# A change to a kernel

A Trainium2 kernel in Tile. Each change is traced through the code before it is run; then its result is given, and at the end why.

## The inputs

From the reference program:

~~~python
D_MODEL = 1024
BATCH = 1
SEQ = 512
DEPTH = 1
DEC_BATCH = 8
DEC_SEQ = 4
PAST_LEN = 512
PAGE_SIZE = 128
D_MIX = D_MODEL
H_ATT = 4
ATT_DQ = 64
ATT_KDIM = 2 * ATT_DQ
ATT_DV = D_MIX // 2 // H_ATT
H_ML = 4
ML_DH = D_MIX // 2 // H_ML
FFN_DIM = 2816
NUM_BUCKETS = 32
MAX_DISTANCE = 128
Q_BLOCK = 128
MLSTM_CHUNK = 64
EPS = 1e-6
D_IN = H_ATT * (2 * ATT_KDIM + ATT_DV) + 4 * H_ML * ML_DH + 2 * H_ML
kernel_name = 'hymba_diffattn_mlstm_macaron_step'
_drawn_inputs = setup_inputs
def setup_inputs(seed: int = 0) -> dict:
    key = jax.random.key(seed)
    ks = jax.random.split(key, 24)
    n_pages = PAST_LEN // PAGE_SIZE
    n_used = DEC_BATCH * n_pages
    n_phys = n_used + n_used // 4
    def nrm(k, shape, s):
        return jax.random.normal(k, shape, jnp.float32) * s
    x_prompt = nrm(ks[0], (BATCH, SEQ, D_MODEL), 1.0)
    x_sample = nrm(ks[1], (DEC_BATCH, DEC_SEQ, D_MODEL), 1.0)
    cache_k = nrm(ks[2], (DEPTH, n_phys, PAGE_SIZE, H_ATT, ATT_KDIM), 1.0)
    cache_v = nrm(ks[3], (DEPTH, n_phys, PAGE_SIZE, H_ATT, ATT_DV), 1.0)
    state_C = nrm(ks[4], (DEPTH, DEC_BATCH, H_ML, ML_DH, ML_DH), 0.1)
    state_n = nrm(ks[5], (DEPTH, DEC_BATCH, H_ML, ML_DH), 0.1)
    state_m = nrm(ks[6], (DEPTH, DEC_BATCH, H_ML), 1.0)
    page_table = jax.random.permutation(ks[7], n_phys)[:n_used].reshape(DEC_BATCH, n_pages).astype(jnp.int32)
    rel_bias = nrm(ks[8], (NUM_BUCKETS, H_ATT), 0.5)
    norm_gains = 1.0 + nrm(ks[9], (DEPTH, 6, D_MODEL), 0.05)
    ffn_w_gate = nrm(ks[10], (DEPTH, 2, D_MODEL, FFN_DIM), D_MODEL ** -0.5)
    ffn_w_up = nrm(ks[11], (DEPTH, 2, D_MODEL, FFN_DIM), D_MODEL ** -0.5)
    ffn_w_down = nrm(ks[12], (DEPTH, 2, FFN_DIM, D_MODEL), FFN_DIM ** -0.5)
    w_in = nrm(ks[13], (DEPTH, D_MODEL, D_IN), D_MODEL ** -0.5)
    b_i = nrm(ks[14], (DEPTH, 1, H_ML), 0.1)
    b_f = jnp.linspace(3.0, 6.0, H_ML, dtype=jnp.float32)[None, None, :] + nrm(ks[15], (DEPTH, 1, H_ML), 0.1)
    b_gates = jnp.concatenate([b_i, b_f], axis=1)
    lam_q = nrm(ks[16], (DEPTH, 2, ATT_DQ), 0.1)
    lam_k = nrm(ks[17], (DEPTH, 2, ATT_DQ), 0.1)
    attn_norm = 1.0 + nrm(ks[18], (DEPTH, ATT_DV), 0.05)
    mlstm_norm = 1.0 + nrm(ks[19], (DEPTH, ML_DH), 0.05)
    w_out = nrm(ks[20], (DEPTH, D_MIX, D_MODEL), D_MIX ** -0.5)
    return {'x_prompt': x_prompt, 'x_sample': x_sample, 'cache_k': cache_k, 'cache_v': cache_v,
            'state_C': state_C, 'state_n': state_n, 'state_m': state_m, 'page_table': page_table,
            'rel_bias': rel_bias, 'norm_gains': norm_gains, 'ffn_w_gate': ffn_w_gate, 'ffn_w_up': ffn_w_up,
            'ffn_w_down': ffn_w_down, 'w_in': w_in, 'b_gates': b_gates, 'lam_q': lam_q, 'lam_k': lam_k,
            'attn_norm': attn_norm, 'mlstm_norm': mlstm_norm, 'w_out': w_out}
def setup_inputs(seed=0):
    import zlib
    import numpy as np
    out = dict(_drawn_inputs(seed))
    spreads = {}
    factors = {'lam_q': 8.0, 'lam_k': 15.978, 'mlstm_norm': 2.971, 'attn_norm': 3.76}
    for name, (base, spread) in spreads.items():
        noise = np.random.default_rng([zlib.crc32(name.encode()), seed]).standard_normal(out[name].shape)
        drawn = base * np.exp(spread * noise) if base else spread * noise
        out[name] = __import__('jax').numpy.asarray(drawn.astype(out[name].dtype))
    for name, factor in factors.items():
        out[name] = (out[name] * factor).astype(out[name].dtype)
    return out
~~~

## The kernel

This version passes the check below. Parts that the changes do not touch are left out, as marked.

~~~python
import math
from contextlib import ExitStack
import numpy as np
import concourse.bass as bass
import concourse.tile as tile
from concourse import mybir
from concourse.bass import IndirectOffsetOnAxis
F32 = mybir.dt.float32
F32R = mybir.dt.float32r
I32 = mybir.dt.int32
AF = mybir.ActivationFunctionType
ALU = mybir.AluOpType
# ... lines 13 to 19 left out
T = SEQ + NS
HA = T // 2
# ... lines 22 to 30 left out
KT = D // 128
KF = FFN // 128
BAND = slice(128 - NS, 128)
WK = 4
PLAIN = 4
KEEP = 16
OWN = KF - KEEP
KH = KEEP // 2
# ... lines 39 to 77 left out
def _constants():
# ... lines 79 to 89 left out
    hh = np.arange(H)
    mix.add("dmask", (ch[:, None] == hh[None, :]) & cv[:, None])
# ... lines 92 to 107 left out
    su.add("delta", np.repeat(hh[:, None] == hh[None, :], NS, axis=1))
# ... lines 109 to 147 left out
    while gens:
        gens = [g for g in gens if next(g, StopIteration) is not StopIteration]
class _Halves:
    def __init__(self, *tiles):
        self.tiles = tiles
    def __getitem__(self, key):
        p, k, *c = key
        if isinstance(k, slice):
            a, b = k.indices(KT)[:2]
            assert a // WK == (b - 1) // WK
            k, i = slice(a % WK, a % WK + b - a), a // WK
        else:
            k, i = k % WK, k // WK
        return self.tiles[i][(p, k, *c)]
class _Builder:
    def __init__(self, tc, ins, outs, ctx):
        self.tc = tc
        self.nc = tc.nc
        self.i = ins
        self.o = outs
        self.ctx = ctx
        self.cb, self.cm, self.cs = _constants()
    def cols(self, half):
        return slice(0, HA) if half == 0 else slice(HA, T)
    def hw(self, half):
        return HA if half == 0 else HB
    def load_raw(self, src, cols):
        nk = src.shape[1]
        t = self.raw.tile([128, 8, 256], F32, name="raw")
        self.nc.sync.dma_start(out=t[:, 0:nk, 0:cols], in_=src)
        return t
    def split(self, raw, nk, c0, pool=None, step=WK, into=None, r0=0):
        wh, wl = into or self.w_tiles(pool)
        w = []
        for k0 in range(0, nk, step):
            n = min(step, nk - k0)
            r = slice(r0 + k0, r0 + k0 + n)
            self.parts(raw[:, k0:k0 + n, c0:c0 + 128], wh[:, r], wl[:, r])
            w += [(wh[:, k, :], wl[:, k, :]) for k in range(r.start, r.stop)]
        return w
    def parts(self, src, high, low):
        self.nc.scalar.copy(out=high, in_=src)
        self.nc.vector.tensor_tensor(out=low, in0=src, in1=high.bitcast(F32), op=ALU.subtract)
    def w_tiles(self, pool=None):
        return [(pool or self.wt).tile([128, KT, 128], F32R, name=name) for name in ("wh", "wl")]
    def mm3(self, ps, w, xh, xl, k0, first, last):
        nc = self.nc
        for k, (wh, wl) in enumerate(w):
            st = first and k == 0
            sp = k0 + k == last - 1
            nc.tensor.matmul(ps, lhsT=wh, rhs=xh(k0 + k), start=st, stop=False)
            nc.tensor.matmul(ps, lhsT=wh, rhs=xl(k0 + k), start=False, stop=False)
            self.last_mm = nc.tensor.matmul(ps, lhsT=wl, rhs=xh(k0 + k), start=False, stop=sp).ins
            yield
    def mmh(self, ps, w, hs, half):
        hh, hl = hs[half][:2]
        return self.mm3(ps, w, lambda k: hh[:, k, :], lambda k: hl[:, k, :], 0, True, KT)
    def acc_tile(self, half):
        return self.acc.tile([128, 512], F32, name="acc")[:, 0:self.hw(half)]
    def smp_tile(self, half):
        return self.smp.tile([128, 512], F32, name="smp")[:, 0:self.hw(half)]
    def ps_tile(self):
        return self.aux.tile([128, 512], F32, name="aux")
    def table(self):
        self.tc.keep_in_program_order(self.nc.scalar.preload_act_table_set("natural_log_exp_and_others"))
    def rstd_act(self, src, dim, out):
        nc = self.nc
        n = out.shape[0]
        nc.scalar.activation(out=out, in_=src, func=AF.Ln, scale=1.0 / dim, bias=self.eps[0:n, 0:1])
        nc.scalar.activation(out=out, in_=out, func=AF.Exp, scale=-0.5)
    def rstd(self, ss, n, out):
        ps = self.ps_tile()
        self.nc.tensor.matmul(ps[:, 0:n], lhsT=self.ones, rhs=ss, start=True, stop=True)
        self.rstd_act(ps[:, 0:n], D, out)
    def h_tiles(self, half, ffn=False):
        n = self.hw(half)
        pool, name = (self.ha, "ha") if ffn else (self.h8, "h8")
        return [pool.tile([128, KT, HA], F32R, name=name)[:, :, 0:n] for _ in range(2)]
    def h_high(self, half, k, gi, hh, xk=None):
        xk = self.X[:, k, self.cols(half)] if xk is None else xk
        self.nc.scalar.activation(out=hh[:, k, :], in_=xk, func=AF.Copy, scale=self.gain[:, gi * KT + k:gi * KT + k + 1])
    def h_low(self, half, k, gi, hh, hl, xk=None):
        xk = self.X[:, k, self.cols(half)] if xk is None else xk
        self.nc.vector.scalar_tensor_tensor(out=hl[:, k, :], in0=xk, scalar=self.gain[:, gi * KT + k:gi * KT + k + 1],
                                            in1=hh[:, k, :].bitcast(F32), op0=ALU.mult, op1=ALU.subtract)
    def h_sums(self, hs, half, adder=None):
        nc = self.nc
        n = self.hw(half)
        ss = self.tmp.tile([128, HA], F32, name="ssp%d" % half, bufs=1)[:, 0:n]
        for k in range(KT):
            if k == 0:
                sq = ss
            elif adder and half:
                sq = self.tmp.tile([128, HA], F32, name="sqe", bufs=4)[:, 0:n]
            else:
                sq = self.tmp.tile([128, HA], F32, name="sq", bufs=3)[:, 0:n]
            nc.scalar.activation(out=sq, in_=self.X[:, k, self.cols(half)], func=AF.Square)
            if k:
                eng = adder if adder and (half == 0 or k < 5) else nc.vector
                eng.tensor_tensor(out=ss, in0=ss, in1=sq, op=ALU.add)
            yield
        hs[half] = (*hs[half][:2], ss, None)
    def rs(self, hs, half):
        hh, hl, ss, r = hs[half]
        if r is None:
            if hs[1 - half][3] is None:
                self.r = self.rp.tile([128, T], F32, name="r")
            r = self.r[:, self.cols(half)]
            self.rstd(ss, self.hw(half), r)
            hs[half] = (hh, hl, ss, r)
        return r
    def post_tiles(self, pool, name):
        self.yt = [pool.tile([128, KT, HA], F32, name=name)[:, :, 0:self.hw(half)] for half in range(2)]
        self.ssp = [self.tmp.tile([128, HA], F32, name="ssp%d" % half, bufs=1)[:, 0:self.hw(half)] for half in range(2)]
    def post_evac(self, ps, m, half, gi, first, add=False, minus=False):
        nc = self.nc
        if add:
            y = self.yt[half][:, m, :]
            nc.vector.tensor_tensor(out=y, in0=ps, in1=y, op=ALU.add)
            ps = y
        g = (self.minus if minus else self.gain)[:, gi * KT + m:gi * KT + m + 1]
        ss = self.ssp[half]
        sq = ss if first else self.tmp.tile([128, HA], F32, name="sqe", bufs=4)[:, 0:self.hw(half)]
        nc.scalar.activation(out=sq, in_=ps, func=AF.Square)
        if not first:
            nc.vector.tensor_tensor(out=ss, in0=ss, in1=sq, op=ALU.add)
        self.last_evac = nc.scalar.activation(out=self.yt[half][:, m, :], in_=ps, func=AF.Copy, scale=g).ins
    def bridge_rstd(self, half):
        r = self.tmp.tile([128, HA], F32, name="rpost", bufs=1)[:, 0:self.hw(half)]
        self.rstd(self.ssp[half], self.hw(half), r)
        return r
    def bridge(self, half, r, gi, hs):
        nc = self.nc
        yt = self.yt[half]
        n = self.hw(half)
        hh, hl = self.h_tiles(half, gi == 4)
        for k in range(0, KT + 2, 2):
            if k < KT:
                xk = self.X[:, k:k + 2, self.cols(half)]
                yk = yt[:, k:k + 2, :]
                nc.vector.tensor_tensor(out=yk, in0=yk, in1=r.unsqueeze(1).to_broadcast([128, 2, n]), op=ALU.mult)
                nc.vector.tensor_tensor(out=xk, in0=xk, in1=yk, op=ALU.add)
                for kk in (k, k + 1):
                    self.h_high(half, kk, gi, hh)
            if k:
                for kk in (k - 2, k - 1):
                    self.h_low(half, kk, gi, hh, hl)
            if k < KT:
                yield
        hs[half] = (hh, hl)
        _run(self.h_sums(hs, half))
        yield
    def ffn_views(self, li):
        return [self.i[n][0, li].rearrange("(k p) m -> p k m", p=128)
                for n in ("ffn_w_gate", "ffn_w_up", "ffn_w_down")]
    def ffn_first(self, li, between=None, lead=None):
        raws = lead or [self.raw.tile([128, 8, 256], F32, name="raw") for _ in range(2)]
        for sub in range(2):
            cs = slice(sub * 128, sub * 128 + 128)
            n = WK if sub == 0 and between else KT
            for k0 in range(0, KT, n):
                for t, w in zip(raws, self.ffn_views(li)):
                    if lead is not None and sub == k0 == 0 and t is raws[0]:
                        continue
                    self.nc.sync.dma_start(out=t[:, k0:k0 + n, cs], in_=w[:, k0:k0 + n, cs])
                    if between and sub and t is raws[0]:
                        between()
        return raws
    def ffn_weights(self, li, first=None, skip=0):
        wg, wu, _ = self.ffn_views(li)
        for mc in range(PLAIN // 2):
            cs = slice(mc * 256, mc * 256 + 256)
            if mc == 0:
                rg, ru = first or self.ffn_first(li)
            else:
                rg = self.load_raw(wg[:, :, cs], 256)
                ru = self.h8.tile([128, 8, 256], F32, name="h8")
                self.nc.sync.dma_start(out=ru, in_=wu[:, :, cs])
            for sub in range(2):
                for r in (rg, ru):
                    if skip:
                        skip -= 1
                    else:
                        yield self.split(r, KT, sub * 128, step=KT)
    def u_tiles(self, li, ctx):
        return ctx.enter_context(self.tc.tile_pool(name="u%d" % li, bufs=1))
    def right_parts(self, gi, place, pool):
        nc = self.nc
        n = place[:, 0:KT]
        def scaled(k0):
            for k in range(k0, k0 + WK):
                nc.vector.scalar_tensor_tensor(out=n[:, k, :], in0=self.X[:, k, :],
                                               scalar=self.minus[:, gi * KT + k:gi * KT + k + 1], in1=self.r,
                                               op0=ALU.mult, op1=ALU.mult)
        scaled(0)
        yield
        h8 = self.h8, "h8"
        places = {p: [(pool, "t")] if p in (1, 5, 6) else [h8] for p in PRODUCTS}
        quarters = [tuple(n[:, k:k + WK, c:c + HALF] for k in (0, WK) for c in (0, HALF))]
        making = self.factors(places, quarters, PRODUCTS)
        for _ in range(2):
            next(making)
            yield
        scaled(WK)
        yield from making
    def factors(self, places, ns, order):
        nc = self.nc
        self.t = t = {p: [] for p in order}
        def less(out, x, y):
            nc.vector.tensor_tensor(out=out, in0=x, in1=y, op=ALU.subtract)
        def neither(out, x, y):
            nc.vector.scalar_tensor_tensor(out=out, in0=x, scalar=-1.0, in1=y, op0=ALU.mult, op1=ALU.subtract)
        for p in order:
            for i, (n11, n12, n21, n22) in enumerate(ns):
                if p == 5:
                    less(n11, n11, n12)
                elif p == 6:
                    neither(n11, n22, n11)
                elif p == 7:
                    less(n12, n22, n12)
                elif p == 4:
                    neither(n21, n21, n11)
                pool, name = places[p][i]
                x = pool.tile([128, 2, WK, HALF], F32R, name=name)
                t[p].append(x)
                self.parts({1: n11, 5: n11, 6: n11, 2: n21, 7: n12, 3: n22, 4: n21}[p], x[:, 0], x[:, 1])
                yield
    def seven(self, ps, p, w, cs=slice(0, 128), first=False, last=False):
        nc = self.nc
        wh, wl = w
        n = WK * len(self.t[p])
        for k in range(n):
            high, low = (self.t[p][k // WK][:, a, k % WK, :] for a in range(2))
# ... lines 381 to 383 left out
            nc.tensor.matmul(ps, lhsT=wh[:, k, cs], rhs=low, start=False, stop=False, skip_group_check=True)
            self.last_mm = nc.tensor.matmul(ps, lhsT=wl[:, k, cs], rhs=high, start=False, stop=sp,
                                            skip_group_check=True).ins
# ... lines 387 to 445 left out
    def ffn(self, li, hs, ws, gpre, gpost, finish, before=None, u=None, lead=None, done=None):
# ... lines 447 to 451 left out
        with ExitStack() as ctx:
            own = u if u is not None else self.u_tiles(li, ctx)
# ... lines 454 to 525 left out
            factors = ctx.enter_context(tc.tile_pool(name="t%d" % li, bufs=3))
            place = own.tile([128, 2 * OWN, T], F32, name="u")
# ... lines 528 to 531 left out
            def raws(m):
                if m == PLAIN:
                    g = place[:, KT:2 * OWN].rearrange("p k t -> p (k t)")[:, 0:2048].rearrange("p (k m) -> p k m", k=KT)
                else:
                    g = self.raw.tile([128, 8, 256], F32, name="raw")
# ... lines 537 to 567 left out
            def put(m, uu):
                i = 2 * (m - KEEP)
                if i == 0:
                    self.own = own.tile([128, 2 * OWN, T], F32R, name="u")
                s = self.own[:, i:i + 4].rearrange("p (a b) t -> p a b t", a=2)
# ... lines 573 to 576 left out
            self.down(li, ns, rows, factors, ctx.enter_context(tc.tile_pool(name="late%d" % li, bufs=2)), xd, gpost,
                      finish)
    def down(self, li, ns, rows, factors, late, xd, gpost, finish):
        nc, tc = self.nc, self.tc
        wd = self.ffn_views(li)[2]
        t, h8 = (factors, "t"), (self.h8, "h8")
        self.table()
        self.post_tiles(self.h8, "h8")
# ... lines 585 to 592 left out
        def raw(a, up, n=KH, pool=None):
            ts = []
            for j in range(2):
                x = pool(j) if pool else self.raw.tile([128, 8, 256], F32, name="raw")
                nc.sync.dma_start(out=x[:, 0:n], in_=rows_of(a, j, up, n))
                ts.append(x)
            return ts
        def more(ts, j, a, up):
            nc.gpsimd.dma_start(out=ts[j], in_=rows_of(a, j, up), accum_op=ALU.add)
        def parted(ts, i, n=KH):
            w = self.w_tiles()
            self.parts(ts[i // 2][:, 0:n, i % 2 * 128:i % 2 * 128 + 128], *(x[:, 0:n] for x in w))
            return w
        def plain(ps, w, half, k0, n, first, last):
            sl = halves[half]
            wh, wl = w
            for k in range(k0, k0 + n):
                h, low = (x[:, sl] for x in rows[KEEP + k])
                nc.tensor.matmul(ps, lhsT=wh[:, k, :], rhs=h, start=first and k == k0, stop=False, skip_group_check=True)
                nc.tensor.matmul(ps, lhsT=wh[:, k, :], rhs=low, start=False, stop=False, skip_group_check=True)
                self.last_mm = nc.tensor.matmul(ps, lhsT=wl[:, k, :], rhs=h, start=False,
                                                stop=last and k == k0 + n - 1, skip_group_check=True).ins
        u = raw(2, 1, OWN)
        g0 = raw(0, 0, KH, lambda j: self.x_tile(j, (128, KH, 256)))
        sums = raw(0, 1, KH, lambda j: late.tile([128, KH, 256], F32, name="late%d" % li))
        for j in range(2):
            more(sums, j, 1, 1)
        lead = [(i, 1, [0, 1]) for i in range(4)] + [(i, 0, [0]) for i in range(4)]
        held = []
        def close():
            i, up, hs, w, ps = held.pop(0)
            for half, p in zip(hs, ps):
                plain(p, w, half, OWN - 2, 2, False, True)
                nc.scalar.activation(out=y[half][:, 4 * up + i, :], in_=p, func=AF.Copy, scale=-1.0 if up else 1.0)
        for i, up, hs in lead:
            if i == 0 and not up:
                u = raw(2, 0, OWN)
            w = parted(u, i, OWN)
            ps = [self.ps_tile()[:, 0:HALF] if (i + half) % 2 else self.acc_tile(0) for half in hs]
            for half, p in zip(hs, ps):
                plain(p, w, half, 0, OWN - 2, True, False)
            held.append((i, up, hs, w, ps))
            if len(held) > 1:
                close()
            if i < 2 and up:
                _take(making, 2)
        close()
        g1 = raw(1, 0)
        a = []
        left = {5: sums, 1: g0, 6: sums, 2: g1, 7: g0}
        for p in DOWN:
            if p == 7:
                u1 = raw(1, 1)
                left[4] = u1
            for i in range(4):
                w = parted(left[p], i)
                if p == 1:
                    a.append(self.acc_tile(0) if i < 3 else self.smp_tile(0))
                ps = self.ps_tile()[:, 0:HALF] if p in (5, 2) else a[i]
                if i % 2 and p in (5, 6):
                    more(sums, i // 2, p - 5, 0)
                if i % 2 and p == 6:
                    more(g0, i // 2, 0, 1)
                self.seven(ps, p, w, first=p in (5, 1, 2), last=p in (5, 2, 4))
                m0, m1 = y[0][:, i, :], y[1][:, i, :]
                if p == 5:
                    nc.scalar.copy(out=m1, in_=ps)
                    x = y[1][:, 4 + i, :]
                    nc.vector.tensor_tensor(out=x, in0=ps, in1=x, op=ALU.add)
                elif p == 1:
                    nc.vector.tensor_tensor(out=m0, in0=ps, in1=m0, op=ALU.add)
                elif p == 6:
                    nc.vector.tensor_tensor(out=m1, in0=ps, in1=m1, op=ALU.add)
                elif p == 2:
                    self.post_evac(ps, i, 0, gpost, i == 0, add=True)
                elif p == 7:
                    self.post_evac(ps, 4 + i, 1, gpost, i == 0, add=True, minus=True)
                else:
                    self.post_evac(ps, 4 + i, 0, gpost, False, add=True, minus=True)
                if p != 5 and i < 2:
                    next(making)
            if p == 7:
                self.X = _Halves(self.x_tile(0), self.x_tile(1))
                for k in range(0, KT, WK):
                    nc.gpsimd.dma_start(out=self.X[:, k:k + WK], in_=xd[:, k:k + WK])
        _run(making)
        u = raw(2, 0, OWN, None if li else lambda j: self.ha.tile([128, OWN, 256], F32, name="ha"))
        next(finish)
        for i in range(4):
            w = parted(sums, i)
            ps = self.acc_tile(1)
            self.seven(ps, 3, w, first=True)
            _take(finish, A_STEPS * i // 3 - A_STEPS * max(0, i - 1) // 3)
            plain(ps, parted(u, i, OWN), 1, 0, OWN, False, True)
            self.post_evac(ps, i, 1, gpost, False, add=True)
        next(finish)
    def next_h(self, gi, weights, take):
        hs = [None, None]
        ws = (weights, [])
        def steps():
            r = self.bridge_rstd(0)
            yield
            yield from self.bridge(0, r, gi, hs)
            ws[1].append(next(weights))
            with self.tc.issue_after(self.last_evac):
                ws[1].extend(next(weights) for _ in range(take - 1))
            yield
            with self.tc.issue_after(self.last_mm):
                r = self.bridge_rstd(1)
            _run(self.bridge(1, r, gi, hs))
            yield
        return hs, ws, steps()
    def memory(self):
        nc, tc, ec = self.nc, self.tc, self.ctx.enter_context
        self.per = ec(tc.tile_pool(name="per", bufs=1))
        self.h8 = ec(tc.tile_pool(name="h8", bufs=4))
        self.raw = ec(tc.tile_pool(name="raw", bufs=2))
        self.wt = ec(tc.tile_pool(name="wt", bufs=3))
        self.tmp = ec(tc.tile_pool(name="tmp", bufs=2))
        self.rp = ec(tc.tile_pool(name="rp", bufs=1))
        self.acc = ec(tc.tile_pool(name="accp", bufs=3, space=PSUM))
        self.aux = ec(tc.tile_pool(name="auxp", bufs=3, space=PSUM))
        self.smp = ec(tc.tile_pool(name="smpp", bufs=2, space=PSUM))
        per = self.per
        self.xp = ec(tc.tile_pool(name="xp", bufs=1))
        self.X = _Halves(self.x_tile(0), self.x_tile(1))
        self.base = per.tile([128, self.cb.w], F32, name="base")
        self.ident = self.base[:, 0:128]
        self.gain = per.tile([128, 48], F32, name="gain")
        self.minus = per.tile([128, 48], F32, name="minus")
        self.ones = per.tile([128, 128], F32, name="ones")
        nc.vector.memset(self.ones, 1.0)
        self.eps = per.tile([128, 1], F32, name="eps")
        nc.vector.memset(self.eps, EPS)
    def x_tile(self, i, shape=(128, WK, T), dtype=F32):
        return self.xp.tile(list(shape), dtype, name="X%d" % i)
    def setup(self):
        nc = self.nc
        order = self.tc.manual_schedule(engines={mybir.EngineType.PE})
        order.__enter__()
        self.table()
        xp = self.i["x_prompt"][0]
        xs = self.i["x_sample"].rearrange("b t d -> (b t) d")
        early = self.tc.tile_pool(name="early", bufs=1)
        pool = early.__enter__()
        xt = pool.tile([128, 6, D], F32, name="xt")
        gt = pool.tile([48, 128], F32, name="gt")
        nc.scalar.dma_start(out=self.base, in_=self.i["c_base"])
        nc.scalar.dma_start(out=gt, in_=self.i["norm_gains"][0].rearrange("g (k p) -> (g k) p", p=128))
        raws = [self.raw.tile([128, 8, 256], F32, name="raw") for _ in range(2)]
        nc.scalar.dma_start(out=raws[0][:, 0:WK, 0:128], in_=self.ffn_views(0)[0][:, 0:WK, 0:128])
        for kk in range(2):
            cs = slice(kk * 512, kk * 512 + 512)
            for b, (t0, n) in enumerate(BLOCKS[0]):
                nc.sync.dma_start(out=xt[0:n, b, cs], in_=xp[t0:t0 + n, cs])
        def second():
            for b, (t0, n) in enumerate(BLOCKS[1]):
                n0 = max(0, min(t0 + n, SEQ) - t0)
                if n0:
                    nc.sync.dma_start(out=xt[0:n0, 3 + b, :], in_=xp[t0:t0 + n0, :])
                if n0 < n:
                    nc.sync.dma_start(out=xt[n0:n, 3 + b, :], in_=xs[t0 + n0 - SEQ:t0 + n - SEQ, :])
        first = self.ffn_first(0, second, raws)
        gp = self.smp.tile([128, 512], F32, name="smp")
        for _ in range(WARM):
            nc.tensor.matmul(gp[:, 0:128], lhsT=self.ones, rhs=self.ones, start=True, stop=True)
        gp = self.ps_tile()
        nc.tensor.transpose(gp[:, 0:48], gt, self.ident[0:48, 0:48])
        nc.vector.tensor_copy(out=self.gain, in_=gp[:, 0:48])
        for gi in (1, 5):
            s = self.gain[:, gi * KT:(gi + 1) * KT]
            nc.vector.tensor_scalar_mul(s, s, 0.5)
        nc.gpsimd.tensor_scalar_mul(self.minus, self.gain, -1.0)
        hs = [self.h_tiles(half, True) for half in range(2)]
        xps = {}
        def turn(half, k):
            c0 = half * HA
# ... lines 770 to 774 left out
        def parts(half, k):
            hh, hl = hs[half][:2]
            self.h_high(half, k, 0, hh, xps[half, k])
            self.h_low(half, k, 0, hh, hl, xps[half, k])
# ... lines 779 to 781 left out
        def sums(*halves):
            _run(*(squares[half] for half in halves))
        w = [[], [], []]
        ps = self.acc_tile(0), self.smp_tile(0), self.smp_tile(0)
        products = [self.mmh(*a, hs, 0) for a in zip(ps, w)]
        parted = {}
        def split(a, k0):
            if a not in parted:
                parted[a] = self.w_tiles()
            w[a].extend(self.split(first[a % 2][:, k0:], WK, a // 2 * 128, into=parted[a], r0=k0))
        def step(a, n):
            _take(products[a], n)
        jobs = {"t": turn, "h": parts, "w": split, "m": step, "s": sums, "q": lambda a: next(squares[a]),
# ... lines 795 to 811 left out
        ps = self.ps_tile()
# ... lines 813 to 860 left out
        ps = self.ps_tile()
# ... lines 862 to 873 left out
    def bias_new(self, mp):
# ... lines 875 to 878 left out
        for g in range(2):
            self.nc.vector.tensor_tensor(out=self.sbnew[:, g, :].rearrange("p (b t) -> p b t", b=NB), in0=nm[:, g],
                                         in1=self.shift[:, 128:128 + NT].unsqueeze(1).to_broadcast([128, NB, NT]), op=ALU.add)
# ... lines 882 to 885 left out
        raw = self.rp.tile([128, 8, 8], F32, name="raw_gates")
        nc.sync.dma_start(out=raw, in_=win[:, :, 28 * 128:28 * 128 + 8])
        w = []
        wh = self.wt.tile([128, KT, 128], F32R, name="wh")
# ... lines 890 to 898 left out
    def mm_gates(self, ps, w, hs, half):
        nc = self.nc
        hh, hl = hs[half][:2]
        for k, (high, both) in enumerate(w):
            for i in range(2) if k == 0 else (1, 0):
                if i == 0:
                    nc.tensor.matmul(ps[0:100], lhsT=both, rhs=hh[:, k, :], start=k == 0, stop=k == KT - 1)
                else:
                    nc.tensor.matmul(ps[0:36], lhsT=high, rhs=hl[:, k, :], start=False, stop=False)
# ... lines 908 to 910 left out
    def gates(self, mp, gk, ig, lf):
# ... lines 912 to 924 left out
        nc.vector.scalar_tensor_tensor(out=lf, in0=lf, scalar=0.0, in1=e, op0=ALU.min, op1=ALU.subtract)
# ... lines 926 to 949 left out
        nc.vector.tensor_tensor(out=row_r, in0=b, in1=m, op=ALU.subtract)
        nc.vector.tensor_copy(out=w[:, 0:128], in_=row_r[:, 0:128])
        nc.vector.tensor_tensor(out=w[:, 128:512].rearrange("h (c t) -> h c t", c=3),
                                in0=row_r[:, 128:512].rearrange("h (c t) -> h c t", c=3),
                                in1=m[:, 0:384].rearrange("h (c t) -> h c t", c=3)[:, :, 127:128].to_broadcast([H, 3, 128]),
                                op=ALU.add)
        nc.vector.tensor_tensor(out=w[:, S].rearrange("h (b t) -> h b t", b=NB),
                                in0=row_r[:, S].rearrange("h (b t) -> h b t", b=NB),
                                in1=m0.unsqueeze(2).to_broadcast([H, NB, NT]), op=ALU.add)
# ... lines 959 to 961 left out
        nc.vector.tensor_tensor(out=ce[0:4], in0=ig, in1=b, op=ALU.subtract)
# ... lines 963 to 965 left out
        for a, row in enumerate((row_r, w)):
            nc.scalar.copy(out=self.rw[0:4, a, :], in_=row[:, 0:SEQ])
            nc.vector.tensor_tensor(out=self.rw[32:36, a, :], in0=row[:, 0:SEQ], in1=self.rw[0:4, a, :].bitcast(F32),
                                    op=ALU.subtract)
# ... lines 970 to 974 left out
        ps = self.ps_tile()
# ... lines 976 to 989 left out
        for a, row in enumerate((row_r[:, S], w[:, S])):
            nc.vector.tensor_tensor(out=ex[:, a], in0=dl, in1=row.unsqueeze(1).to_broadcast([H, H, NS]), op=ALU.mult)
# ... lines 992 to 998 left out
        ps = self.ps_tile()
# ... lines 1000 to 1006 left out
        nc.vector.tensor_tensor(out=ds, in0=ps[0:NS, 0:128].rearrange("p (h t) -> p h t", h=H),
                                in1=cs.unsqueeze(2).to_broadcast([NS, H, NS]), op=ALU.add)
        nc.vector.tensor_tensor(out=ds, in0=ds, in1=self.scv("mask32").unsqueeze(1).to_broadcast([NS, H, NS]), op=ALU.add)
# ... lines 1010 to 1013 left out
        nc.vector.tensor_tensor(out=wl_, in0=ds, in1=self.scv("lastm").unsqueeze(1).to_broadcast([NS, H, NS]), op=ALU.mult)
# ... lines 1015 to 1018 left out
        ps = self.ps_tile()
# ... lines 1020 to 1026 left out
        ps = self.acc_tile(half)
# ... lines 1028 to 1037 left out
        for half in range(2):
# ... lines 1039 to 1042 left out
        ps = self.ps_tile()
# ... lines 1044 to 1048 left out
        ps = self.ps_tile()
# ... lines 1050 to 1074 left out
    def key_parts(self, k):
        nc = self.nc
        self.ks = [self.pg.tile([128, 528], F32R, name="cs", bufs=2)[:, 0:SEQ] for _ in range(2)]
        for c, kc in enumerate(self.ks):
            own, other = self.comp(c)
            nc.scalar.copy(out=kc[own], in_=k[own, 0:SEQ])
            nc.vector.tensor_tensor(out=kc[other], in0=k[own, 0:SEQ], in1=kc[own].bitcast(F32), op=ALU.subtract)
    def query_parts(self, q):
        nc = self.nc
        self.qt = qt = self.pg.tile([128, 4, 128], F32R, name="vb", bufs=1)
        for c in range(2):
            own, other = self.comp(c)
            for rows in (own, other):
                nc.scalar.copy(out=qt[rows, c, :], in_=q[own])
            for rows in (own, other):
                nc.vector.tensor_tensor(out=qt[rows, 2 + c, :], in0=q[own], in1=qt[own, c, :].bitcast(F32),
                                        op=ALU.subtract)
    def attn_block(self, h, qb, q, k, vt):
# ... lines 1093 to 1101 left out
        for c in range(2):
# ... lines 1103 to 1109 left out
            if f:
                nc.vector.tensor_tensor_reduce(L[:, 0:f], ps[:, 0:f], strip[:, 0:1].to_broadcast([128, f]), 1.0, -3.0e38,
# ... lines 1112 to 1128 left out
        ps = self.ps_tile()
# ... lines 1130 to 1144 left out
    def attn_samples(self):
# ... lines 1146 to 1158 left out
        for g in range(2):
# ... lines 1160 to 1207 left out
            nc.vector.tensor_tensor_reduce(Ls[:, 0:f], lg[:, 0:f], self.sbias[:, 0:1].to_broadcast([128, f]), 1.0, -3.0e38,
# ... lines 1209 to 1271 left out
    def ml_head(self, h, q, k, v):
# ... lines 1273 to 1280 left out
        nc.vector.tensor_tensor(out=E, in0=br.rearrange("p (c t) -> p c t", c=4),
                                in1=self.mcv("tri").unsqueeze(1).to_broadcast([128, 4, 128]), op=ALU.add)
# ... lines 1283 to 1294 left out
        ps = self.ps_tile()
# ... lines 1296 to 1335 left out
    def ml_state(self):
        nc = self.nc
        sC = self.i["state_C"][0]
        for h in range(H):
            for q2 in range(2):
                C = self.pg.tile([128, 4, 132], F32, name="cs", bufs=2)
                nc.gpsimd.dma_start(out=C[:, :, 0:128], in_=sC[4 * q2:4 * q2 + 4, h].rearrange("b d e -> d b e"))
                nc.gpsimd.tensor_copy(out=C[:, :, 128:130],
                                      in_=self.ncol[:, 16 * q2:16 * q2 + 16].rearrange("p (b h) -> p b h", h=H)[:, :, h:h + 1].to_broadcast([128, 4, 2]))
                yield C
    def ml_sample_head(self, h):
# ... lines 1347 to 1353 left out
        ps = self.ps_tile()
# ... lines 1355 to 1366 left out
        nc.vector.tensor_tensor(out=kr[b1], in0=ks, in1=kr[b0].bitcast(F32), op=ALU.subtract)
        for b in (b0, b1):
            nc.scalar.copy(out=vr[b], in_=vs[:, 0:128])
        nc.vector.tensor_tensor(out=vr[b2], in0=vs[:, 0:128], in1=vr[b0].bitcast(F32), op=ALU.subtract)
# ... lines 1371 to 1391 left out
        for q2 in range(2):
            C = ahead[q2]
            vb = self.pg.tile([128, 4, 128], F32R, name="vb", bufs=1)
            nc.vector.tensor_tensor(out=vb, in0=vr.bitcast(F32).unsqueeze(1).to_broadcast([128, 4, 128]),
                                    in1=maskb[:, 4 * q2:4 * q2 + 4].unsqueeze(2).to_broadcast([128, 4, 128]), op=ALU.mult)
# ... lines 1397 to 1404 left out
        ps = self.ps_tile()
# ... lines 1406 to 1415 left out
        ps = self.ps_tile()
# ... lines 1417 to 1428 left out
        ps = self.acc_tile(half)
# ... lines 1430 to 1444 left out
    def mix(self, hs, ws, gpost, finish, before):
# ... lines 1446 to 1460 left out
        with ExitStack() as ctx:
            ec = ctx.enter_context
# ... lines 1463 to 1471 left out
            def run(g, steps=1, marks=()):
                for _ in g:
                    with ExitStack() as after:
                        for ins in marks:
                            after.enter_context(tc.issue_after(ins))
# ... lines 1477 to 1480 left out
            with gkp as gk:
# ... lines 1482 to 1487 left out
                def gate_rows(ps, half):
                    r, sl = self.rs(hs, half), self.cols(half)
                    low = self.tmp.tile([128, HA], F32, name="sqe", bufs=4)[0:36, 0:self.hw(half)]
                    nc.scalar.copy(out=low, in_=ps[64:100])
                    nc.vector.tensor_tensor(out=low, in0=ps[0:36], in1=low, op=ALU.add)
                    nc.vector.tensor_tensor(out=ig[:, sl], in0=low[0:4], in1=r[0:4, :], op=ALU.mult)
                    nc.vector.tensor_tensor(out=lf[:, sl], in0=low[32:36], in1=r[32:36, :], op=ALU.mult)
# ... lines 1495 to 1514 left out
                run(project((v, None), *((aq[h], asc) for h in range(1, 1 + NQ))), 2, (self.last_mm, mark.ins))
# ... lines 1516 to 1583 left out
            def mixed(half):
                a, b = self.h_tiles(half)
                for k in range(KT):
                    y = self.X[:, k, self.cols(half)]
                    nc.scalar.copy(out=a[:, k, :], in_=y)
                    nc.vector.tensor_tensor(out=b[:, k, :], in0=y, in1=a[:, k, :].bitcast(F32), op=ALU.subtract)
# ... lines 1590 to 1615 left out
        self.ha = self.ctx.enter_context(tc.tile_pool(name="ha1", bufs=4))
        with tc.tile_pool(name="wt2", bufs=KT - KEPT) as pool:
# ... lines 1618 to 1628 left out
    def final(self):
# ... lines 1630 to 1637 left out
        def plain(t0, n, x, kk):
            ps = self.ps_tile()
            for k in range(4):
                nc.tensor.transpose(ps[0:n, k * 128:k * 128 + 128], self.X[:, kk * 4 + k, t0:t0 + n], self.ident)
            nc.scalar.copy(out=x[0:n, kk * 512:kk * 512 + 512], in_=ps[0:n, :])
        def before():
            for t0, n, x in blocks[1]:
                for kk in range(2):
                    plain(t0, n, x, kk)
        def turn(i, kk, last):
# ... lines 1648 to 1650 left out
            elif i == 2 and kk == last // 4:
# ... lines 1652 to 1654 left out
            for k in sorted(range(kk * 4, kk * 4 + 4), key=lambda k: k == last):
                c = (k - kk * 4) * 128
                nc.tensor.transpose(ps[0:n, c:c + 128], self.yt[1][:, k, t0 - HA:t0 - HA + n], self.ident)
            return ps[0:n]
        def out(i, kk, ps, r):
            t0, n, x = blocks[1][i]
            cs = slice(kk * 512, kk * 512 + 512)
# ... lines 1662 to 1668 left out
        def store(i, kk):
            t0, n, x = blocks[1][i]
            cs = slice(kk * 512, kk * 512 + 512)
# ... lines 1672 to 1679 left out
        for k in range(0, KT, 4):
            xk = self.X[:, k:k + 4, 0:HA]
            yk = self.yt[0][:, k:k + 4, :]
            nc.vector.tensor_tensor(out=yk, in0=yk, in1=r.unsqueeze(1).to_broadcast([128, 4, HA]), op=ALU.mult)
            nc.vector.tensor_tensor(out=xk, in0=xk, in1=yk, op=ALU.add)
        yield
        yield
        for t0, n, x in blocks[0]:
            for kk in range(2):
                plain(t0, n, x, kk)
# ... lines 1690 to 1692 left out
        sums = self.acc.tile([128, 512], F32, name="acc")[:, 0:3]
        for i, (t0, n, _) in enumerate(blocks[1]):
            nc.tensor.matmul(sums[:, i:i + 1], lhsT=self.ssp[1][:, t0 - HA:t0 - HA + 128], rhs=self.ones[:, 0:1],
                             start=True, stop=True)
        self.rstd_act(sums, D, rt)
        last = 3
        order = (1 - last // 4, last // 4)
        with self.tc.manual_schedule(engines={mybir.EngineType.Activation}):
            for kk in order:
                out(0, kk, turn(0, kk, last), rt[:, 0:1])
            for kk in order:
                for i in (1, 2):
                    out(i, kk, turn(i, kk, last), rt[:, i:i + 1])
            for kk in order:
                for i in (2, 1, 0):
                    store(i, kk)
        yield
        yield
    def build(self):
        self.memory()
        hs2, ws2, fin = self.next_h(2, self.mix_weights(), 3)
        with ExitStack() as ctx:
            self.ha = ctx.enter_context(self.tc.tile_pool(name="ha0", bufs=4))
# ... lines 1716 to 1732 left out
def kernel(**inputs):
# ... lines 1734 to 1736 left out
    arrays, ins, outs = {}, {}, {}
# ... lines 1738 to 1740 left out
    for name, a in data.items():
        arrays[f"in_{name}_dram"] = a
        ins[name] = nc.dram_tensor(f"in_{name}_dram", a.shape, mybir.dt.from_np(a.dtype), kind="ExternalInput").ap()
    for i, (name, shape) in enumerate(_OUTS):
        outs[name] = nc.dram_tensor(f"out_{i}_dram", shape, F32, kind="ExternalOutput").ap()
    with tile.TileContext(nc) as tc:
        with ExitStack() as ctx:
            _Builder(tc, ins, outs, ctx).build()
    r = _run(nc, [arrays], core_ids=[0])
    return tuple(r.results[0][f"out_{i}_dram"] for i in range(len(_OUTS)))
~~~

## The check

Each version is built for the chip and then run in the instruction-level simulator with its race detector on. The run must end, and the outputs must be finite and agree with the reference within bounds. A version can fail by a data race, a semaphore race, a deadlock, NaN or inf, wrong values, a read of memory that it has not written, or a refusal by the build. The simulator fills memory that was never written with NaN and refuses most reads of bytes that still belong to an earlier tile. Tile gives a tile its slot at its first write; tiles of one tag take their slots in the order in which the code first writes them, while other ready work may be reordered; a deadlock over slots is found when the kernel is built. The race detector takes semaphore waits and drains, with what follows from them, as order. Queue order serves between TensorE's matmuls and transposes, except in the row-tile case below; on another engine it does not order a compute instruction's write after an earlier compute instruction's read, whatever the distance. It also counts as data races, when nothing orders them, two engines on one PSUM bank and 32-partition quadrant, reads included; two matmuls from different row tiles of one tiling mode into one bank and quadrant; and two Pool instructions in which different Q7 cores both read or both write the same 16 partitions, the cores being counted from each operand's start partition. A wait on an engine's compute instruction covers its earlier compute instructions. Most reads of SBUF or PSUM bytes last written under another tensor's name are refused, padding included.

## Change 1, to the kernel above

~~~diff
--- before.py
+++ after.py
@@ -228,8 +228,9 @@
         self.nc.scalar.activation(out=hh[:, k, :], in_=xk, func=AF.Copy, scale=self.gain[:, gi * KT + k:gi * KT + k + 1])
     def h_low(self, half, k, gi, hh, hl, xk=None):
         xk = self.X[:, k, self.cols(half)] if xk is None else xk
-        self.nc.vector.scalar_tensor_tensor(out=hl[:, k, :], in0=xk, scalar=self.gain[:, gi * KT + k:gi * KT + k + 1],
-                                            in1=hh[:, k, :].bitcast(F32), op0=ALU.mult, op1=ALU.subtract)
+        return self.nc.vector.scalar_tensor_tensor(out=hl[:, k, :], in0=xk,
+                                                   scalar=self.gain[:, gi * KT + k:gi * KT + k + 1],
+                                                   in1=hh[:, k, :].bitcast(F32), op0=ALU.mult, op1=ALU.subtract).ins
     def h_sums(self, hs, half, adder=None):
         nc = self.nc
         n = self.hw(half)
@@ -281,17 +282,21 @@
         yt = self.yt[half]
         n = self.hw(half)
         hh, hl = self.h_tiles(half, gi == 4)
+        low = None
         for k in range(0, KT + 2, 2):
             if k < KT:
                 xk = self.X[:, k:k + 2, self.cols(half)]
                 yk = yt[:, k:k + 2, :]
-                nc.vector.tensor_tensor(out=yk, in0=yk, in1=r.unsqueeze(1).to_broadcast([128, 2, n]), op=ALU.mult)
+                with ExitStack() as behind:
+                    if half and low:
+                        behind.enter_context(self.tc.issue_after(low))
+                    nc.vector.tensor_tensor(out=yk, in0=yk, in1=r.unsqueeze(1).to_broadcast([128, 2, n]), op=ALU.mult)
                 nc.vector.tensor_tensor(out=xk, in0=xk, in1=yk, op=ALU.add)
                 for kk in (k, k + 1):
                     self.h_high(half, kk, gi, hh)
             if k:
                 for kk in (k - 2, k - 1):
-                    self.h_low(half, kk, gi, hh, hl)
+                    low = self.h_low(half, kk, gi, hh, hl)
             if k < KT:
                 yield
         hs[half] = (hh, hl)
~~~

### Trace

1. The diff, hunk by hunk.
- Hunk 1, `h_low`: the same `nc.vector.scalar_tensor_tensor` with the same operands (`hl[:, k, :]`, `xk`, the `gain` column, `hh[:, k, :]`). It now returns `.ins`.
- Hunk 2, `bridge`: adds `low = None`. The VectorE multiply `yk = yk * r` is wrapped in an `ExitStack` that enters `self.tc.issue_after(low)` when `half and low`. `low` takes the result of each `h_low`. No tile, tag, bank, shape or index changes. The new items are ordering edges on the VectorE queue.

2. Is `.ins` available on the result of this builder? The printed code takes it from `nc.tensor.matmul(...).ins` in `mm3` and from `nc.scalar.activation(...).ins` in `post_evac`. It also uses `mark.ins` in `mix`, whose source is left out. A VectorE builder is a method of the same kind, and no printed line sets it apart. The other caller, `parts` in `setup`, runs `self.h_low(half, k, 0, hh, hl, xps[half, k])` and discards the value. The emitted instruction is unchanged there.

3. Is `half and low` evaluated safely? For `half == 0` the test stops at 0 and never looks at `low`. For `half == 1` it tests `None` first, then an instruction object. `issue_after` already receives such objects in `with self.tc.issue_after(self.last_evac)`. The `ExitStack` form matches `after.enter_context(tc.issue_after(ins))` in `run`, and `ExitStack` is imported at the top of the file.

4. The loop for `half == 1`. `D_MODEL = 1024` gives `KT = 8`, so k runs 0, 2, 4, 6, 8. M(k) is the multiply, A(k) the add into `X`, H(kk) the ScalarE `h_high` and L(kk) the VectorE `h_low`.
- k = 0: `low` is None, no edge. M(0), A(0), H0, H1. `if k:` is false.
- k = 2: `low` is still None, no edge. M(2), A(2), H2, H3, then L0, L1. `low` = L1.
- k = 4: edge M(4) behind L1. A(4), H4, H5, L2, L3. `low` = L3.
- k = 6: edge M(6) behind L3. A(6), H6, H7, L4, L5. `low` = L5.
- k = 8: `k < KT` is false, so no multiply. L6, L7.

Each call with `half == 1` therefore gains two edges. Both ends of each edge sit on VectorE, and each points back to an instruction traced earlier.

5. Can an edge close a cycle of data dependencies? L1 reads `X[:, 1]`, written by A(0), and `hh[:, 1]`, written by H1. H1 reads `X[:, 1]` after A(0), which follows M(0). L3 needs A(2), H3 and M(2). Neither chain contains M(4) or M(6).

A coarse dependency per tile is the remaining suspicion, since `X` is two tiles through `_Halves` (rows 0 to 3 in `X0`, rows 4 to 7 in `X1`) and `yt` is one tile. M(4) touches only `yt[:, 4:6]` and `r`. L1 and L3 touch neither tile. Any dependency drawn from the access history points from a later instruction to an earlier one, the same direction as the new edges, so no data cycle forms.

6. Can an edge close a cycle over slots? This is the real risk. M(4) now comes after L1, and L1 writes `hl`, which needs a slot. `hl` takes its slot at L0, and `hh` at H0.

For `gi == 4` the tiles come from `self.ha`, tag `ha`, `bufs=4` in both printed pools. The two `bridge` calls take two tiles each, four in all. For the `ffn` at li = 0, `down` also takes `ha` tiles for `u`, but that bridge has `gi == 2` (`self.next_h(2, self.mix_weights(), 3)`) and draws on `h8`.

For `gi == 2` the tag is `h8`, `bufs=4`, and `down` runs `self.post_tiles(self.h8, "h8")`, so `yt[0]` and `yt[1]` hold two slots. The bridge for half 0 takes `hh0` and `hl0`, and the bridge for half 1 wants `hh1` and `hl1`. That gives six tiles over four slots.

7. The count of step 6, followed through. During the bridge for half 1, `yt[1]` is live until A(6), and `hh0` and `hl0` stay live for the later matmuls (`hh, hl = hs[half][:2]`). `yt[0]` is released after A(6) of half 0. If all five of `yt[1]`, `hh0`, `hl0`, `hh1` and `hl1` draw on four slots, `hl1` needs one of them to be released:
- `yt[1]` held, `hh0` held, `hl0` held: three slots.
- `hh1` takes the slot left by `yt[0]` at H0: four slots.
- `hl1` has no free slot at L0.

In the passing version L0 simply waits. M(4), A(4), M(6) and A(6) do not depend on it and may be reordered ahead of it. A(6) is the last reader of `yt[1]`, the slot is released, and L0 then proceeds.

8. The same state with the new edge. L0 waits for a slot of `h8`. L1 writes the same tile `hl1`, so it cannot run before that slot exists. M(4) is behind L1. The release of `yt[1]` needs M(4), A(4), M(6) and A(6). The chain is: slot for `hl1`, then L1, then M(4), then release of `yt[1]`, then slot for `hl1`. That is a cycle unless `hh0` or `hl0` is released independently.

9. Can `hh0` or `hl0` be released first? Their readers are the matmuls of `mix`: `mm_gates`, and the projections through `mmh`, which read `hs[half]` against every weight block of `w_in`. The weights pass through `wt` with `bufs=3` per tag, and a `for half in range(2):` loop stands in the projection region. `D_IN` is 1536 + 2048 + 8 columns, which is 28 blocks of 128 plus the gates. A weight tile used by both halves is released only after its half-1 matmuls, which read `hl1`. With three slots, at most three blocks of half-0 work run before a half-1 matmul must finish. `hh0` and `hl0` therefore stay live beyond the first need of `hl1`. The bodies of `project` and `mix_weights` are left out, but `gate_rows(ps, half)` and `run(project(...))` show both halves in use throughout `mix`.

10. Is the bridge with `gi == 2` really fed by `h8` tiles for `yt`? `down` holds `self.post_tiles(self.h8, "h8")` with no condition on `li`, and `h_tiles` gives `(self.h8, "h8")` when `ffn` is false, that is when `gi != 4`. `build` creates `fin` from `next_h(2, ...)`, and `down` drives it with `next(finish)`. Both conditions of step 7 hold at the end of the first feed-forward block. The `t` tiles placed in `h8` only add pressure to the tag.

11. Remaining places. No wait is removed, and no operand or value changes, so races, NaN and wrong values are not newly opened. The bridge with `gi == 4` has four `ha` slots for four tiles and should be unaffected.

12. Weighing. The single fault is the slot cycle in tag `h8` at `gi == 2`: `hl1` needs the slot of `yt[1]`, whose release now lies behind L1. It does not depend on the schedule, given that `hh0` and `hl0` live through the projections, which is the one link resting partly on lines left out. The forecast is a deadlock found when the kernel is built.

Verdict before the run: it deadlocks (chance of passing: 14 in 100).

### Result

The version deadlocked.

~~~text
DeadlockException: Deadlock detected!
Tile X0_12086 (needed by I-12087, InstDMACopy from kernel.py::602) is waiting for a slot of tag 'X0' (without tag= or offset=, a tile's tag is its name) of pool 'xp' (bufs=1); all of that tag's slots are held by X0_3964.
Tile X1_12088 (needed by I-12089, InstDMACopy from kernel.py::602) is waiting for a slot of tag 'X1' (without tag= or offset=, a tile's tag is its name) of pool 'xp' (bufs=1); all of that tag's slots are held by X1_3965.
Tile raw_4859 (needed by I-4860, InstDMACopy from kernel.py::177) is waiting for a slot of tag 'raw' (without tag= or offset=, a tile's tag is its name) of pool 'raw' (bufs=2); all of that tag's slots are held by raw_4662, raw_4799.
Tile wh_4664 (needed by I-4666, InstTensorCopy from kernel.py::189) is waiting for a slot of tag 'wh' (without tag= or offset=, a tile's tag is its name) of pool 'wt' (bufs=3); all of that tag's slots are held by wh_4390, wh_4403, wh_4411.
Tile h8_4474 (needed by I-4483, InstTensorScalarPtr from kernel.py::231) is waiting for a slot of tag 'h8' (without tag= or offset=, a tile's tag is its name) of pool 'h8' (bufs=4); all of that tag's slots are held by h8_2989, h8_4200, h8_4201, h8_4473.
If the tiles on a line above must be live at the same time, raise bufs= for their tag or give some of them another tag.
  line 1751, in kernel: with tile.TileContext(nc) as tc:
~~~

## Trying a fix

Step 8 found this cycle: h8_4474 is `hl1`, and I-4483 at line 231 is L0. Of the holders, h8_2989 is likely `yt[1]`, h8_4200 and h8_4201 `hh0` and `hl0`, h8_4473 `hh1`. At `gi == 2` no multiply may wait for L1 or L3.

~~~diff
--- before.py
+++ after.py
@@ -289,5 +289,5 @@
                 yk = yt[:, k:k + 2, :]
                 with ExitStack() as behind:
-                    if half and low:
+                    if half and low and gi == 4:
                         behind.enter_context(self.tc.issue_after(low))
                     nc.vector.tensor_tensor(out=yk, in0=yk, in1=r.unsqueeze(1).to_broadcast([128, 2, n]), op=ALU.mult)
~~~

At `gi == 2` M(4) and M(6) can again precede L0, so `yt[1]` releases its `h8` slot. At `gi == 4` the edges stay, and the four `ha` slots of `ha1` suffice for `hh` and `hl` of both halves. The risk is the left-out call of `post_tiles` in `mix`: if its `yt` also draws on `ha`, six tiles meet four slots and the same cycle returns there. Chance of passing: 62 in 100.

The patched version passed the check.

The run confirms that dropping the edges at `gi == 2` cures the slot cycle, and that those left at `gi == 4` close no other; it was not run on a chip. The forecast's doubt concerned the left-out `post_tiles` call in `mix`: the pass rules out a deadlock there, but does not show which pool `yt` uses. The patch gives up the change's order at `gi == 2`. The message's other remedies, more `bufs` for `h8` or another tag for some of its tiles, were not tried; the printed code does not settle whether SBUF has room for them.

## Why change 1 failed

The check's statement gives the first half of the rule: a tile takes its slot at its first write. The message shows the other half: tiles still in use keep theirs. A writer waiting for a slot must therefore not stand ahead of the work that frees it. Before the change nothing ordered the later multiplies behind `h_low`, so they could run first and free `yt[1]`.

On a chip. The build stops while the instructions are being ordered, so no program exists and nothing reaches a chip.

The trace in hindsight. Step 8 decided it, on the slot count of step 7. Step 9 rested on the left-out bodies of `project` and `mix_weights`; the message bears out its conclusion, since both tiles of half 0 likely stand among the holders while a `wh` tile waits too. Step 2 assumed `.ins` on a VectorE builder, and the build reaching scheduling confirms it. Step 11 expected the bridge with `gi == 4` to be unaffected. Its caller is left out, but the patched version keeps those edges and passes, which bears the step out.

To carry over. When a Tile change adds an ordering edge, such as one from `issue_after`, behind an instruction that writes a newly allocated tile, count the live tiles of that tag against `bufs`. If the tag is full, check whether the delayed instruction lies on the path that releases the slot the new tile needs.
